# A change to a kernel

A Trainium2 kernel in raw Bass. Each change is traced through the code before it is run; then its result is given, and at the end why.

## The inputs

From the reference program:

~~~python
D_MODEL = 1024
BATCH = 1
SEQ = 512
DEPTH = 2
N_EVEN = (DEPTH + 1) // 2
N_ODD = DEPTH // 2
HG_HEADS = 4
HG_DK = 128
HG_DV = 128
HG_WIDTH = HG_HEADS * HG_DK
HG_CHUNK = 32
CV_CH = D_MODEL - HG_HEADS * HG_DV
CV_K = 31
IN_COLS = 4 * HG_WIDTH + 2 * CV_CH
POOL_WINDOWS = (2, 4, 8, 16)
POOL_GROUPS = len(POOL_WINDOWS)
POOL_CH = D_MODEL // POOL_GROUPS
MEM_LEN = 256
XA_HEADS = 4
XA_DH = D_MODEL // XA_HEADS
D_FF = -(-(8 * D_MODEL) // (3 * 256)) * 256
ALPHA = (2 * DEPTH) ** 0.25
BETA = (8 * DEPTH) ** -0.25
LN_EPS = 1e-5
RMS_EPS = 1e-6
N_A_LAYERS = DEPTH // 2
N_B_LAYERS = DEPTH - N_A_LAYERS
GLA_HEADS = 4
GLA_KEY_DIM = D_MODEL // 2
GLA_VAL_DIM = D_MODEL
GLA_HK = GLA_KEY_DIM // GLA_HEADS
GLA_HV = GLA_VAL_DIM // GLA_HEADS
GLA_GATE_RANK = 16
GLA_GATE_NORM = 16.0
GLA_CHUNK = 64
A_PROJ = 2 * GLA_KEY_DIM + 2 * GLA_VAL_DIM + GLA_GATE_RANK
SWA_HEAD_DIM = 64
SWA_Q_HEADS = D_MODEL // SWA_HEAD_DIM
SWA_GROUP = 8
SWA_KV_HEADS = SWA_Q_HEADS // SWA_GROUP
def setup_inputs(seed=0):
    out = dict(first_inputs(seed))
    for name, value in second_inputs(seed + 1).items():
        if name != "x":
            out[name + "_2"] = value
    return out
def setup_inputs(seed=0):
    import zlib
    import numpy as np
    out = dict(_drawn_inputs(seed))
    spreads = {}
    factors = {'lb_param': 4.502,
     'mem_ln_g': 8.0,
     'mem_ln_b': 3.469,
     'hg_norm_g': 8.0,
     'cv_b': 5.804,
     'cv_ln_g': 8.0,
     'cv_ln_b': 8.0,
     'pool_scale': 6.3,
     'a_onorm_2': 4.872,
     'kv_norm_2': 8.0,
     'b_sinks_2': 35.172,
     'ln_mlp_2': 3.784,
     'ln_final_2': 7.449}
    for name, (base, spread) in spreads.items():
        noise = np.random.default_rng([zlib.crc32(name.encode()), seed]).standard_normal(out[name].shape)
        drawn = base * np.exp(spread * noise) if base else spread * noise
        out[name] = __import__('jax').numpy.asarray(drawn.astype(out[name].dtype))
    for name, factor in factors.items():
        out[name] = (out[name] * factor).astype(out[name].dtype)
    return out
~~~

## The kernel

This version passes the check below. Parts that the changes do not touch are left out, as marked.

~~~python
import math
from contextlib import ExitStack
import numpy as np
import concourse.bass as bass
from concourse import mybir
F32 = mybir.dt.float32
F32R = mybir.dt.float32r
U32 = mybir.dt.uint32
ACT = mybir.ActivationFunctionType
ALU = mybir.AluOpType
AX = mybir.AxisListType
D, T, P = 1024, 512, 128
KT = D // P
TT = T // P
MEM = 256
MT = MEM // P
# ... lines 17 to 20 left out
HEADS = 4
# ... lines 22 to 31 left out
UNITS = {}
N_UNITS = 0
for _name, _n in STAGES:
    UNITS[_name] = N_UNITS
# ... lines 36 to 82 left out
FILL = {}
def side(n):
    return (n + (n > UNITS["skv"])) % 2
def plan_banks():
    used, full = [0] * 8, [0] * 8
    def fill(key, bank, unit=None):
        FILL[key] = (bank, used[bank], 0, unit, full[bank] + 1, 0)
        used[bank] += 1
        full[bank] += unit is None
# ... lines 92 to 95 left out
        for key, b, unit in fills:
# ... lines 97 to 102 left out
    def pair(stage, j):
        n = UNITS[stage] + j
        fill((stage, j, 0), 2 * side(n))
        fill((stage, j, 1), 2 * side(n) + 1, n)
# ... lines 107 to 117 left out
    def gla():
        for h in range(HEADS + 1):
# ... lines 120 to 122 left out
            for head in (0, 1) if h == 0 else (h + 1,):
                if head < HEADS:
                    fill(("gla", "scores", head), 4)
                    fill(("gla", "kend", head), 5)
            if h < HEADS:
                fill(("gla", "o", h, 0), 6)
# ... lines 129 to 152 stand in the diff
                step(j - 2)
            pair(stage, j)
        for s in range(2, steps):
# ... lines 156 to 204 left out
            c += k + 1
        for f in downs(name, "last", c):
            fill(*f)
# ... lines 208 to 214 stand in the diff
            pairs("mixo", 4)
        else:
            def pool_values(g):
# ... lines 218 to 269 left out
SUMMED = 2
POOL_TILES = 4 * KT
HG_FILLER = [("mk0", j) for j in range(4)] + [("mv0", j) for j in range(4)]
# ... lines 273 to 281 left out
        self.eng, self.sem, self.n, self.i, self.per = eng, sem, 0, None, 0
    def step(self, ins):
        ins.then_inc(self.sem, 1)
        self.n += 1
        return self.n
    def wait(self, n=None):
        self.eng.wait_ge(self.sem, at(self.i, self.per, self.n if n is None else n))
# ... lines 289 to 297 left out
    def next(self, name, k=1):
        self.n[name] = self.n.get(name, 0) + k
        self.eng.wait_ge(self.sems[name], self.n[name])
    def skip(self, name, k):
        self.n[name] = self.n.get(name, 0) + k
SIGNALS = [
    "first_hi", "first_lo",
    "x_hi",
    "tile_ready",
# ... lines 307 to 330 left out
def build(nc, x, mem, params, consts, table, w_gk2, sinks, w, out):
    scratch = nc.dram_tensor("rel_scratch", [16, P, 384], F32, kind="Internal").ap()
    with ExitStack() as ctx:
        def sb(stack, name, shape, dt=F32):
            return stack.enter_context(nc.sbuf_tensor(name, shape, dt))
        def new_sem(name):
            return ctx.enter_context(nc.semaphore(name))
        sem = {n: new_sem(n) for n in SIGNALS}
# ... lines 339 to 352 left out
        ident = sb(ctx, "ident", [P, P])
        ones = sb(ctx, "ones", [P, P])
# ... lines 355 to 362 left out
        rsum = sb(ctx, "rsum", [P, 2, TT])
        rsnk = sb(ctx, "rsnk", [P, 2, TT])
        rinv = sb(ctx, "rinv", [P, 2, TT])
        hdec = sb(ctx, "hdec", [P, 2, 16])
        hmask = gmask = sb(ctx, "mask", [P, P])
        nskb = sb(ctx, "nskb", [P, 16])
        eps = sb(ctx, "eps", [P, 1])
# ... lines 370 to 376 left out
        kend_hg = sb(alias, "kend_hg", [P, KT, T])[:, KT // 2:, :]
# ... lines 378 to 381 left out
        sum_x = sb(ctx, "sum_x", [P, T])
        sum_q = sb(ctx, "sum_q", [P, T])
        sq = sb(ctx, "sq", [P, 2, T])
        vh1 = sb(alias, "vh1", [P, D], F32R)
        alias.close()
        mean = sb(ctx, "mean", [P, T])
        rstd = sb(ctx, "rstd", [P, T])
# ... lines 389 to 391 left out
        mk = sb(first, "mk", [P, KT, MEM])
        vl0 = sb(alias, "vl0", [P, MT * D], F32R)
        alias.close()
        mv = sb(first, "mv", [P, MT * D])
        mixer = ExitStack()
        hb = sb(mixer, "hb", [P, HEADS, T])
        hk = sb(mixer, "hk", [P, HEADS, T])
        hq = sb(mixer, "hq", [P, HEADS, T])
# ... lines 400 to 406 stand in the diff
        mixer.close()
        mk1 = sb(first, "mk1", [P, KT, MEM])
        vl1 = sb(alias, "vl1", [P, MT * D], F32R)
# ... lines 410 to 468 left out
        bias = sb(swa_mem, "bias", [P, 16, 2 * P])
# ... lines 470 to 478 left out
        def bank(key):
            return banks[FILL[key][0]]
        def wait_full(eng, key, i=None):
            b, _, _, unit, n, per = FILL[key]
            if unit is None:
                eng.wait_ge(bank_full[b], at(i, per, n))
            else:
                eng.wait_ge(unit_used, at(i, per, unit + 1))
        def wait_free(eng, key, i=None):
            b, n, per = FILL[key][:3]
            if n:
                eng.wait_ge(bank_free[b], at(i, per, n))
        def wait_drained(eng, key, i=None):
            b, n, per = FILL[key][:3]
            eng.wait_ge(bank_free[b], at(i, per, n + 1))
        def free(ins, key):
            ins.then_inc(bank_free[FILL[key][0]], 1)
        def col(name, k=0):
            c = COL[name] + k
            return prm[:, c:c + 1]
        LN_TAIL = {"mixn0": "mix", "mixn1": "mix", "xan0": "xa", "xan1": "xa", "ffnn0": "ffn", "ffnn1": "ffn"}
        def pair_keys(stage, n=4):
# ... lines 501 to 573 left out
        def _(pe):
            seen = Seen(pe, sem)
            def mm(dst, a, b, start, stop):
                return pe.matmul(dst, a, b, start=start, stop=stop)
# ... lines 578 to 581 left out
            def full(ins, key):
                b, _, _, unit, _, _ = FILL[key]
                ins.then_inc(bank_full[b] if unit is None else unit_used, 1)
# ... lines 585 to 589 left out
                seen.next("tile_ready")
# ... lines 591 to 693 left out
            def mem_src(k):
                return memh[:, k, :], meml[:, k, :]
            def filler(stage):
                for j in range(2):
                    if stage[:2] == "mk":
# ... lines 699 to 787 stand in the diff
                    wait_free(pe, ("gla", "scores", h))
                    for t in range(TT):
                        a = slice(t * P, (t + 1) * P)
                        last = mm(bank(("gla", "scores", h))[:, a], gk[:, h, a], gq[:, h, a], True, True)
                    full(last, ("gla", "scores", h))
                    wait_free(pe, ("gla", "kend", h))
# ... lines 794 to 797 left out
                def within_chunks(h, half):
                    key = ("gla", "o", h, half)
                    wait_free(pe, key)
                    for s in range(2):
                        t = 2 * half + s
                        mm(bank(key)[:, s * 2 * P:(s + 1) * 2 * P], sum_x[:, t * P:(t + 1) * P],
                           gv[:, t, h * 2 * P:(h + 1) * 2 * P], s == 0, False)
                def state_steps(h, t):
                    for c in range(2):
                        if 2 * t + c == 2 * TT - 1:
                            continue
                        key = ("gla", "ds", h, 2 * t + c)
                        wait_free(pe, key)
                        r = slice(64 * c, 64 * c + 64)
                        full(mm(bank(key)[:, 0:2 * P], kT[r, t * P:(t + 1) * P],
                                gv[r, t, h * 2 * P:(h + 1) * 2 * P], True, True), key)
                def across_chunks(h, t):
                    key = ("gla", "o", h, t // 2)
                    for c in range(2):
# ... lines 817 to 819 left out
                        wait_drained(pe, ("gla", "ds", h, i - 1))
# ... lines 821 to 824 left out
                def feature_major(h):
                    for half in range(2):
                        wait_drained(pe, ("gla", "o", h, half))
                    for d in range(2):
                        key = ("gla", "oT", h, d)
                        wait_free(pe, key)
                        for t in range(TT):
                            last = pe.transpose(bank(key)[:, t * P:(t + 1) * P], osc[:, t, d * P:(d + 1) * P], ident[:, :])
                        full(last, key)
# ... lines 834 to 981 left out
            feature_unit("q", 1)
            token_half("v", 0, 0, xtile, TT)
            token_half("v", 0, 1, xtile, TT)
# ... lines 985 to 991 stand in the diff
                    pe.wait_ge(w_lo_ready, c + 1)
                    for m in range(2):
                        wait_free(pe, ("mixo", j, m))
                for k in tiles:
                    if ready:
                        ready(k)
                    for m in range(2):
                        last = mm3(bank(("mixo", j, m))[:, :], weights(c, k * 256 + m * P, P), xtile(k), k == 0, k == KT - 1)
# ... lines 1000 to 1005 stand in the diff
            mixed(0, range(4, KT), tile_ready)
            mixed(1, range(4, KT))
            feature_unit("mixo", 2)
# ... lines 1009 to 1145 left out
                    half_unit("sq", 1 + it // 4, it // 2 % 2, range(4 * (it % 2), 4 * (it % 2) + 4), ytile)
# ... lines 1147 to 1194 left out
            feature_unit("sq", 0, ytile, ready=tile_and_sums("r2"))
# ... lines 1196 to 1212 left out
        def _(act):
            seen = Seen(act, sem)
            steps = Tally(act, act_steps)
            def give(ins, name):
                ins.then_inc(sem[name], 1)
# ... lines 1218 to 1230 left out
            def drain(key, dst, src, func=ACT.Copy, i=None, **kw):
                wait_full(act, key, i)
                free(act.activation(dst, src, func, **kw), key)
            def drain_pair(stage, j, dst, n=T, func=ACT.Copy, **kw):
                for m in range(2):
                    drain((stage, j, m), dst(m), bank((stage, j, m))[:, 0:n], func, **kw)
# ... lines 1237 to 1240 left out
            def high(k, src, scale=None, dst=None):
                kw = {} if scale is None else {"scale": scale}
                give(act.activation((xh if dst is None else dst)[:, k, :], src, ACT.Copy, **kw), "x_hi")
# ... lines 1244 to 1247 left out
            def root_mean_square(key, n):
                wait_full(act, key)
                free(act.activation(rstd[:, :], bank(key)[:, :], ACT.Ln, scale=1.0 / n, bias=eps[:, :]), key)
                wait_drained(act, key)
                give(act.activation(rstd[:, :], rstd[:, :], ACT.Exp, scale=-0.5), "rstd_ready")
# ... lines 1253 to 1320 left out
            def chunks(name, final_squares=True):
# ... lines 1322 to 1326 left out
                def up(tag, c, chunk, i=None):
                    if not (gate and tag == "first"):
                        split_hi(c + 1, i, per)
                    if gate:
                        for m in range(2):
                            key = (name, tag, "g", m)
                            drain(key, sil[:, m, :], bank(key)[:, :], ACT.Silu, i)
                        split_hi(c + 2, i, per)
                    for m in range(2):
# ... lines 1336 to 1338 left out
                        else:
                            act.wait_ge(sem["hf_ready"], at(i, 4, 2 * (base - 2 * FFN_CHUNKS + chunk) + m + 1))
# ... lines 1341 to 1362 left out
                for k in range(KT):
                    wait_drained(act, (name, "last", "d", k))
                    if name == "mlp0":
                        high(k, xs[:, k, :], col("kvn", k))
                    else:
# ... lines 1368 to 1437 stand in the diff
                    if h == 0:
                        seen.next("b_ready", HEADS)
                    if h:
                        seen.next("kq_ready")
                        wait_full(act, ("gla", "kend", h - 1))
                    give(act.activation(geb[:, :], gb[:, h, :], ACT.Exp, scale=1.0 / 16.0), "eb_ready")
                    give(act.activation(genb[:, :], gb[:, h, :], ACT.Exp, scale=-1.0 / 16.0), "eb_ready")
                def scaled_rows(h, half):
# ... lines 1446 to 1448 left out
                    for s in range(2):
                        t = 2 * half + s
                        last = act.activation(osq[:, s, :], bank(key)[:, s * 2 * P:(s + 1) * 2 * P], ACT.Square,
                                              accum_out=rsum[:, h % 2, t:t + 1])
                    steps.step(last)
                    steps.wait()
                    steps.step(act.activation(r, rsum[:, h % 2, 2 * half:2 * half + 2], ACT.Ln, scale=1.0 / (2 * P), bias=eps[:, :]))
                    steps.wait()
                    steps.step(act.activation(r, r, ACT.Exp, scale=-0.5))
                    steps.wait()
# ... lines 1459 to 1463 left out
                def outputs(h):
                    for d in range(2):
                        wait_drained(act, ("gla", "oT", h, d))
                        high(2 * h + d, mh[:, h % 2, d, :])
                prepare(0)
                last_values()
                for h in range(HEADS):
                    drain(("gla", "kend", h), kT[:, :], bank(("gla", "kend", h))[:, :])
# ... lines 1472 to 1487 left out
            def cross_attention(l):
                name = f"xa{l}"
                def step(h):
# ... lines 1491 to 1499 left out
                    if h < HEADS:
                        seen.next("rowmax_ready")
                        for t in range(TT):
                            key = (name, "s", h, t // 2)
                            last = act.activation(pr[:, h % 2, t, :], bank(key)[:, (t % 2) * MEM:(t % 2 + 1) * MEM], ACT.Exp,
                                                  bias=rmax[:, h % 2, t:t + 1], accum_out=rsum[:, h % 2, t:t + 1])
# ... lines 1506 to 1523 left out
            act.activation(w_hi[:, 0, UNIT // 2:], w_raw[:, 0, UNIT // 2:], ACT.Copy).then_inc(w_hi_ready, 1)
            for k in range(4, KT):
                if k % 2 == 0:
                    act.wait_ge(x_loaded[k // 2 + 1], 16)
# ... lines 1528 to 1534 stand in the diff
            split_hi(U + 2)
            split_hi(U + 3)
            drain_pair("ag1", 0, lambda m: cacc[:, 2 + m, :], func=ACT.Sigmoid)
# ... lines 1538 to 1556 left out
            drain_pair("q", 0, lambda m: hq[:, m, :])
# ... lines 1558 to 1562 left out
            steps.wait()
            give(act.activation(memh[:, :, :].rearrange("p k t -> p (k t)"), mk[:, :, :].rearrange("p k t -> p (k t)"), ACT.Copy), "memn_ready")
            drain_pair("q", 1, lambda m: hq[:, 2 + m, :])
# ... lines 1566 to 1568 left out
            def values_out():
                for t in range(TT):
                    drain(("v", 0, t), hv[:, t, :], bank(("v", 0, t))[:, :])
            split_hi(UNITS["v"] + 1)
            split_hi(UNITS["v"] + 2)
            def conv_squares():
# ... lines 1575 to 1582 stand in the diff
                steps.step(act.activation(cacc[:, k, :], cacc[:, k, :], ACT.Silu, scale=col("cv_g", k), bias=col("cv_lb", k)))
                steps.wait()
                high(4 + k, cacc[:, k, :])
            act.preload_act_table_set("natural_log_exp_and_others")
            residual(pair_keys("mixo"), UNITS["mixo"], 4, None, first=1)
            for l in range(2):
# ... lines 1589 to 1591 left out
                queries_ahead(lambda j: j and split_hi(UNITS[f"xq{l}"] + j + 1),
                              lambda j: drain_pair(f"xq{l}", j, lambda m: qf[:, 2 * j + m, :], scale=0.0625),
# ... lines 1594 to 1600 left out
                if l == 0:
                    n = UNITS[FILLER["ffnn0"]] + 2
                    seen.skip("tile_ready", POOL_TILES)
                    def values_out(g):
                        for half in range(2):
                            key = ("pool", "z", g, half)
                            drain(key, zt[:, g, 2 * half:2 * half + 2, :],
                                  bank(key)[:, :].rearrange("p (t n) -> p t n", t=2))
                    def scaled(k):
                        seen.next("tile_ready")
# ... lines 1611 to 1725 left out
        def _(dve):
# ... lines 1727 to 1729 left out
            def give(ins, name):
                ins.then_inc(sem[name], 1)
                made[name] = made.get(name, 0) + 1
# ... lines 1733 to 1749 left out
            def rest(k, src, gain=None, hi=None, lo=None):
                h, l = (xh if hi is None else hi)[:, k, :].bitcast(F32), (xl if lo is None else lo)[:, k, :]
                seen.next("x_hi")
                if gain is None:
                    return dve.tensor_tensor(l, src, h, ALU.subtract)
                return dve.scalar_tensor_tensor(l, src, gain, h, ALU.mult, ALU.subtract)
# ... lines 1756 to 1766 left out
            def add_to_sums(k, has_mean, x_at, tiles=KT, late=SUMMED):
                if k == 0 or k >= tiles - late:
                    return
                if has_mean:
                    add_to_sum_x(k, x_at)
                add_to_sum_q(k, tiles, late)
# ... lines 1773 to 1796 left out
                            give(rest(k, xs[:, k, :], col(gain, k), yh, yl), "tile_ready")
                        sums_behind(k, keys, has_mean, 0 if gain else 1)
                    for k in () if not gain or j == n_units - 1 else (2 * j, 2 * j + 1):
                        give(rest(k, xs[:, k, :], col(gain, k), yh, yl), "tile_ready")
# ... lines 1801 to 1860 left out
                give(rest(k, xs[:, k, :]), "tile_ready")
# ... lines 1862 to 1932 left out
            def conv_taps(pair):
                done = [0, 0]
                for j in range(TAPS):
                    for m in range(2):
# ... lines 1937 to 1939 left out
                        if j == 0:
                            ins = dve.tensor_scalar(a, u, wj, col("cv_b", ct), ALU.mult, ALU.add)
                        else:
                            dve.wait_ge(dve_steps, done[m])
                            ins = dve.scalar_tensor_tensor(a, u, wj, a, ALU.mult, ALU.add)
# ... lines 1945 to 1949 left out
            conv = {"it": iter(())}
            def taps(n):
# ... lines 1952 to 2051 stand in the diff
                def prepare(h):
                    dec = hdec[:, h % 2, 0:8]
                    seen.next("eb_ready", 2)
# ... lines 2055 to 2057 left out
                    steps.wait()
# ... lines 2059 to 2061 left out
                def state_steps(h, t):
                    for c in range(2):
# ... lines 2064 to 2067 left out
                        src = bank(key)[:, 0:2 * P]
                        to = gs[:, ((i + 1) % 8) * 2 * P:((i + 1) % 8 + 1) * 2 * P]
# ... lines 2070 to 2072 left out
                        else:
                            wait_drained(dve, ("gla", "ds", h, i - 1))
# ... lines 2075 to 2082 left out
                def outputs(h):
                    for d in range(2):
                        give(rest(2 * h + d, mh[:, h % 2, d, :]), "tile_ready")
                def masked_scores(h):
                    key = ("gla", "scores", h)
                    wait_full(dve, key)
                    free(dve.copy_predicated(sum_x[:, :].rearrange("p (t s) -> p t s", t=TT),
                                             gmask[:, :].bitcast(U32).unsqueeze(1).broadcast_to([P, TT, P]),
                                             bank(key)[:, :].rearrange("p (t s) -> p t s", t=TT)), key)
# ... lines 2092 to 2110 left out
            def cross_attention(l):
                name = f"xa{l}"
                def step(h, unit=None):
# ... lines 2114 to 2131 left out
                    if h < HEADS:
# ... lines 2133 to 2138 left out
                        steps.wait()
# ... lines 2140 to 2154 left out
                give(rest(k, xs[:, k, :]), "tile_ready")
# ... lines 2156 to 2158 left out
                give(rest(k, xs[:, k, :]), "tile_ready")
            dve.wait_ge(w_hi_ready, 1)
            first_rest(slice(UNIT // 2, UNIT)).then_inc(w_lo_ready, 1)
            for k in range(4, KT):
                give(rest(k, xs[:, k, :]), "tile_ready")
# ... lines 2164 to 2166 left out
            steps.wait()
            steps.step(dve.tensor_tensor(lbm[:, :], lbm[:, :], lbp[:, 2, :], ALU.max))
            steps.wait()
# ... lines 2170 to 2172 left out
            steps.wait()
            steps.step(dve.tensor_tensor(lbm[:, :], lbm[:, :], lbs[:, 2, :], ALU.add))
            steps.wait()
            steps.step(dve.reciprocal(lbm[:, :], lbm[:, :]))
            steps.wait()
            steps.step(dve.tensor_tensor(lb0[:, :], lbs[:, 0, :], lbm[:, :], ALU.mult))
# ... lines 2179 to 2185 stand in the diff
                    wait_full(dve, key)
                    wait_drained(dve, (gates, 0, m))
# ... lines 2188 to 2190 left out
            def memory_sums():
# ... lines 2192 to 2195 left out
                steps.wait()
# ... lines 2197 to 2200 left out
                steps.wait()
# ... lines 2202 to 2235 left out
            steps.wait()
# ... lines 2237 to 2250 left out
                wait_drained(dve, ("q", j, 1))
            dve.wait_ge(hmask_loaded, 16)
            def clear_kpad():
# ... lines 2254 to 2261 stand in the diff
            residual(pair_keys("mixo"), UNITS["mixo"], 4, True, ALPHA, first=1)
            for l in range(2):
                stage = FILLER[f"mixn{l}"]
# ... lines 2265 to 2488 left out
~~~

## The check

Each version is built for the chip and then run in the instruction-level simulator with its race detector on. The run must end, and the outputs must be finite and agree with the reference within bounds. A version can fail by a data race, a semaphore race, a deadlock, NaN or inf, wrong values, a read of memory that it has not written, or a refusal by the build. The simulator fills memory that was never written with NaN and refuses most reads of bytes that still belong to an earlier tile. The race detector takes semaphore waits and drains, with what follows from them, as order. Queue order serves between TensorE's matmuls and transposes, except in the row-tile case below; on another engine it does not order a compute instruction's write after an earlier compute instruction's read, whatever the distance. It also counts as data races, when nothing orders them, two engines on one PSUM bank and 32-partition quadrant, reads included; two matmuls from different row tiles of one tiling mode into one bank and quadrant; and two Pool instructions in which different Q7 cores both read or both write the same 16 partitions, the cores being counted from each operand's start partition. A wait on an engine's compute instruction covers its earlier compute instructions. Most reads of SBUF or PSUM bytes last written under another tensor's name are refused, padding included.

## Change 1, to the kernel above

~~~diff
--- before.py
+++ after.py
@@ -129,24 +129,28 @@
                 fill(("gla", "o", h, 1), 7)
                 for i in range(2 * TT - 1):
                     fill(("gla", "ds", h, i), i % 4)
-    def linear_attention(name, filler):
+    def recurrence():
         for h in range(HEADS):
-            fill((name, "scores", h), 4)
-            fill((name, "kend", h), 5)
-            if filler and filler[2 * h][0] == "mk0":
-                pair(*filler[2 * h])
-            elif filler:
+            if h == 0:
+                fill(("hg", "scores", 0), 4)
+                fill(("hg", "kend", 0), 5)
+            fill(("hg", "o", h), 6 + h % 2)
+            fill(("hg", "ds", h, 0), 4)
+            fill(("hg", "ds", h, 1), 5)
+            if h < 2:
+                pair("mk0", 2 * h)
+            else:
                 token_pair("mv0", h - 2, MT)
             if h:
-                fill((name, "ssq", h - 1), 6 + (h - 1) % 2)
-            fill((name, "o", h, 0), 6 + h % 2)
-            fill((name, "ds", h, 0), 4)
-            fill((name, "ds", h, 1), 5)
-            if filler and filler[2 * h + 1][0] == "mk0":
-                pair(*filler[2 * h + 1])
-            fill((name, "ds", h, 2), 4)
-            fill((name, "ds", h, 3), 5)
-        fill((name, "ssq", HEADS - 1), 6 + (HEADS - 1) % 2)
+                fill(("hg", "oT", h - 1), 6 + (h - 1) % 2)
+            fill(("hg", "ds", h, 2), 4)
+            fill(("hg", "ds", h, 3), 5)
+            if h < 2:
+                pair("mk0", 2 * h + 1)
+            if h + 1 < HEADS:
+                fill(("hg", "scores", h + 1), 4)
+                fill(("hg", "kend", h + 1), 5)
+        fill(("hg", "oT", HEADS - 1), 4)
     def queries_ahead(stage, step, steps):
         for j in range(4):
             if j >= 2:
@@ -208,7 +212,7 @@
     pairs("ag0", 1), pairs("a0", 1), pairs("ag1", 1), pairs("f", 2)
     norm("memn")
     pairs("g", 2), pairs("a1", 1), pairs("q", 2), token_pair("v", 0, TT)
-    linear_attention("hg", HG_FILLER)
+    recurrence()
     norm("cvn")
     for l in range(2):
         if l == 0:
@@ -400,7 +404,7 @@
         hv = sb(mixer, "hv", [P, TT, HEADS * P])
         hg = sb(mixer, "hg", [P, HEADS, T])
         cacc = sb(mixer, "cacc", [P, 4, T])
-        hs = sb(mixer, "hs", [P, 8 * P])
+        hs = sb(mixer, "hs", [P, 15 * P])
         heb = sb(mixer, "heb", [P, T])
         henb = sb(mixer, "henb", [P, T])
         cu = sb(mixer, "cu", [P, 2, TAPS - 1 + T])
@@ -699,89 +703,73 @@
                         feature_unit(stage, j, mem_src, MEM)
                     else:
                         token_half(stage, 0, j, mem_src, MT)
-            def linear_attention(name, chunk, q, k, states, kend, kpad, v_at, dv, filler):
-                cpt = P // chunk
-                slots = 8
-                w_ = dv * P
+            def recurrence():
                 def unit(j):
-                    if filler:
-                        stage, jj = filler[j]
-                        if stage == "mk0":
-                            feature_unit(stage, jj, mem_src, MEM)
-                        else:
-                            token_half(stage, jj // 2, jj % 2, mem_src, MT)
-                def square_sum(h):
-                    key = (name, "ssq", h)
-                    seen.next("osq_ready")
-                    wait_free(pe, key)
-                    for d in range(dv):
-                        last = mm(bank(key)[:, :], ones[:, :], sq[:, 1 - d, :], d == 0, d == dv - 1)
-                    full(last, key)
+                    stage, jj = HG_FILLER[j]
+                    if stage == "mk0":
+                        feature_unit(stage, jj, mem_src, MEM)
+                    else:
+                        token_half(stage, jj // 2, jj % 2, mem_src, MT)
                 def open_head(h):
                     seen.next("kq_ready")
-                    wait_free(pe, (name, "scores", h))
+                    wait_free(pe, ("hg", "scores", h))
                     for t in range(TT):
                         a = slice(t * P, (t + 1) * P)
-                        last = mm(bank((name, "scores", h))[:, a], k[:, h, a], q[:, h, a], True, True)
-                    full(last, (name, "scores", h))
-                    wait_free(pe, (name, "kend", h))
+                        last = mm(bank(("hg", "scores", h))[:, a], hk[:, h, a], hq[:, h, a], True, True)
+                    full(last, ("hg", "scores", h))
+                    wait_free(pe, ("hg", "kend", h))
                     for t in range(TT):
                         a = slice(t * P, (t + 1) * P)
-                        last = pe.transpose(bank((name, "kend", h))[:, a], kend[:, a], ident[:, :])
-                    full(last, (name, "kend", h))
+                        last = pe.transpose(bank(("hg", "kend", h))[:, a], henb[:, a], ident[:, :])
+                    full(last, ("hg", "kend", h))
+                def within_chunks(h):
+                    wait_drained(pe, ("hg", "scores", h))
+                    wait_free(pe, ("hg", "o", h))
+                    for t in range(TT):
+                        a = slice(t * P, (t + 1) * P)
+                        mm(bank(("hg", "o", h))[:, a], sum_x[:, a], hv[:, t, h * P:(h + 1) * P], t == 0, False)
+                def state_steps(h, t):
+                    key = ("hg", "ds", h, t)
+                    wait_free(pe, key)
+                    for c in range(4 if t < TT - 1 else 3):
+                        last = mm(bank(key)[:, c * P:(c + 1) * P], kend_hg[:, t, c * P:(c + 1) * P],
+                                  hv[:, t, h * P:(h + 1) * P], True, True)
+                    full(last, key)
+                def across_chunks(h):
+                    key = ("hg", "o", h)
+                    for t in range(TT):
+                        wait_drained(pe, ("hg", "ds", h, t))
+                        for c in range(4):
+                            i = 4 * t + c
+                            if i == 0:
+                                continue
+                            last = mm(bank(key)[32 * c:32 * c + 32, t * P:(t + 1) * P], hq[:, h, i * 32:(i + 1) * 32],
+                                      hs[:, (i - 1) * P:i * P], False, t == TT - 1)
+                    full(last, key)
+                def feature_major(h):
+                    key = ("hg", "oT", h)
+                    wait_drained(pe, ("hg", "o", h))
+                    wait_free(pe, key)
+                    for t in range(TT):
+                        a = slice(t * P, (t + 1) * P)
+                        last = pe.transpose(bank(key)[:, a], rstd[:, a], ident[:, :])
+                    full(last, key)
+                open_head(0)
                 for h in range(HEADS):
-                    open_head(h)
+                    within_chunks(h)
+                    wait_drained(pe, ("hg", "kend", h))
+                    state_steps(h, 0)
+                    state_steps(h, 1)
                     unit(2 * h)
                     if h:
-                        square_sum(h - 1)
-                    wait_drained(pe, (name, "scores", h))
-                    for d in range(dv):
-                        wait_free(pe, (name, "o", h, d))
-                        for t in range(TT):
-                            a = slice(t * P, (t + 1) * P)
-                            mm(bank((name, "o", h, d))[:, a], v_at(t, h * w_ + d * P, P), sum_x[:, a], t == 0, False)
-                    wait_drained(pe, (name, "kend", h))
-                    def state_steps(t):
-                        key = (name, "ds", h, t)
-                        wait_free(pe, key)
-                        for c in range(cpt):
-                            if t * cpt + c == T // chunk - 1:
-                                break
-                            last = mm(bank(key)[:, c * w_:(c + 1) * w_], kpad[:, t, c * P:(c + 1) * P],
-                                      v_at(t, h * w_, w_), True, True)
-                        full(last, key)
-                    def across_chunks(t):
-                        wait_drained(pe, (name, "ds", h, t))
-                        for c in range(t * cpt, (t + 1) * cpt):
-                            if c == 0:
-                                continue
-                            a = slice(c * chunk, (c + 1) * chunk)
-                            for d in range(dv):
-                                s = (c % slots) * w_ + d * P
-                                end = c == T // chunk - 1
-                                last = mm(bank((name, "o", h, d))[:, a], states[:, s:s + P], q[:, h, a], False, end)
-                                if end:
-                                    full(last, (name, "o", h, d))
-                        if t == 1 and filler:
-                            last.then_inc(sem["inter_done"], 1)
-                    if filler:
-                        state_steps(0)
-                        state_steps(1)
-                        unit(2 * h + 1)
-                        across_chunks(0)
-                        state_steps(2)
-                        across_chunks(1)
-                        state_steps(3)
-                    else:
-                        for t in range(TT):
-                            state_steps(t)
-                        across_chunks(0)
-                        across_chunks(1)
-                    across_chunks(2)
-                    across_chunks(3)
-                if filler:
-                    square_sum(HEADS - 1)
-                return square_sum
+                        feature_major(h - 1)
+                    state_steps(h, 2)
+                    state_steps(h, 3)
+                    unit(2 * h + 1)
+                    if h + 1 < HEADS:
+                        open_head(h + 1)
+                    across_chunks(h)
+                return feature_major
             def gated_attention():
                 def open_head(h):
                     seen.next("kq_ready")
@@ -985,7 +973,7 @@
             pe.wait_ge(ident_loaded, 16)
             seen.next("mem_ready")
             wait_drained(pe, ("v", 0, 3))
-            linear_attention("hg", 32, hq, hk, hs, henb, kend_hg, lambda t, c, n: hv[:, t, c:c + n], 1, HG_FILLER)
+            last_of_mixer = recurrence()
             def mixed(j, tiles, ready=None):
                 c = UNITS["mixo"] + j
                 if tiles[0] == 0:
@@ -1000,6 +988,7 @@
                         if k == KT - 1:
                             full(last, ("mixo", j, m))
             mixed(0, range(0, 3), tile_ready)
+            last_of_mixer(HEADS - 1)
             layer_norm_sums("cvn", lambda k: cacc[:, k, :], lambda k: pe.wait_ge(sem["conv_ready"], k + 1), 4, all_tiles=True)
             mixed(0, range(3, 4), tile_ready)
             mixed(1, range(0, 4))
@@ -1368,70 +1357,71 @@
                         square(k, xs[:, k, :])
                         if name == "ffn1" and k == KT - 2:
                             split_hi(UNITS["gq"])
-            def linear_attention(name, chunk, b_, eb, kend, kpad, scale, dv, out_tile, filler, last_values, before_last=None):
+            def recurrence():
                 def prepare(h):
                     if h == 0:
                         seen.next("b_ready", HEADS)
                     if h:
                         seen.next("kq_ready")
-                        wait_full(act, (name, "kend", h - 1))
-                    give(act.activation(eb[:, :], b_[:, h, :], ACT.Exp, scale=scale), "eb_ready")
-                    give(act.activation(kend[:, :], b_[:, h, :], ACT.Exp, scale=-scale), "eb_ready")
+                        wait_full(act, ("hg", "kend", h - 1))
+                    give(act.activation(heb[:, :], hb[:, h, :], ACT.Exp), "eb_ready")
+                    give(act.activation(henb[:, :], hb[:, h, :], ACT.Exp, scale=-1.0), "eb_ready")
                 def unit(j):
-                    if filler:
-                        stage, jj = filler[j]
-                        c = UNITS[stage] + jj
-                        split_hi(c + 1)
-                        if stage == "mk0":
-                            drain_pair(stage, jj, lambda m: mk[:, 2 * jj + m, :], MEM)
-                        else:
-                            for t in range(MT * (jj % 2)):
-                                f = t * D + jj // 2 * T
-                                drain((stage, jj // 2, t), mv[:, f:f + T], bank((stage, jj // 2, t))[:, :])
-                def finish(h):
-                    root_mean_square((name, "ssq", h), dv * P)
-                def outputs(h):
-                    for d in range(dv):
-                        seen.next("y_ready")
-                        high(dv * h + d, out_tile(h, d))
-                prepare(0)
-                last_values()
-                seen.next("kpad_ready")
-                for h in range(HEADS):
-                    key = (name, "kend", h)
+                    stage, jj = HG_FILLER[j]
+                    c = UNITS[stage] + jj
+                    split_hi(c + 1)
+                    if stage == "mk0":
+                        drain_pair(stage, jj, lambda m: mk[:, 2 * jj + m, :], MEM)
+                    else:
+                        for t in range(MT * (jj % 2)):
+                            f = t * D + jj // 2 * T
+                            drain((stage, jj // 2, t), mv[:, f:f + T], bank((stage, jj // 2, t))[:, :])
+                def padded_keys(h):
+                    key = ("hg", "kend", h)
                     wait_full(act, key)
-                    for c in range(P // chunk):
-                        r = slice(c * chunk, (c + 1) * chunk)
-                        last = act.activation(kpad[r, :, c * P:(c + 1) * P],
+                    for c in range(4):
+                        r = slice(c * 32, (c + 1) * 32)
+                        last = act.activation(kend_hg[r, :, c * P:(c + 1) * P],
                                               bank(key)[r, :].rearrange("p (t n) -> p t n", t=TT), ACT.Copy)
                     free(last, key)
+                def scaled_rows(h):
+                    key = ("hg", "o", h)
+                    r = rinv[:, h % 2, :]
+                    wait_full(act, key)
+                    for t in range(TT):
+                        a = slice(t * P, (t + 1) * P)
+                        last = act.activation(mean[:, a], bank(key)[:, a], ACT.Square, accum_out=rsum[:, h % 2, t:t + 1])
+                    steps.step(last)
+                    steps.wait()
+                    steps.step(act.activation(r, rsum[:, h % 2, :], ACT.Ln, scale=1.0 / P, bias=eps[:, :]))
+                    steps.wait()
+                    steps.step(act.activation(r, r, ACT.Exp, scale=-0.5))
+                    steps.wait()
+                    for t in range(TT):
+                        a = slice(t * P, (t + 1) * P)
+                        last = act.activation(rstd[:, a], bank(key)[:, a], ACT.Copy, scale=rinv[:, h % 2, t:t + 1])
+                    free(last, key)
+                def outputs(h):
+                    seen.next("y_ready")
+                    high(h, hq[:, h, :])
+                prepare(0)
+                values_out()
+                seen.next("kpad_ready")
+                padded_keys(0)
+                for h in range(HEADS):
                     unit(2 * h)
-                    if h >= 2 and not filler:
-                        outputs(h - 2)
-                    if h and filler:
-                        finish(h - 1)
                     if h + 1 < HEADS:
                         prepare(h + 1)
                     else:
                         seen.next("kq_ready")
-                    if h and not filler:
-                        finish(h - 1)
-                    if h and filler:
+                    if h:
                         outputs(h - 1)
                     unit(2 * h + 1)
-                    for d in range(dv):
-                        wait_full(act, (name, "o", h, d))
-                        last = act.activation(sq[:, 1 - d, :], bank((name, "o", h, d))[:, :], ACT.Square)
-                    give(last, "osq_ready")
-                    for d in range(dv):
-                        drain((name, "o", h, d), out_tile(h, d), bank((name, "o", h, d))[:, :])
-                if filler:
-                    split_hi(UNITS["mixo"] + 1)
-                else:
-                    outputs(HEADS - 2)
-                finish(HEADS - 1)
-                if before_last:
-                    before_last()
+                    if h + 1 < HEADS:
+                        padded_keys(h + 1)
+                    scaled_rows(h)
+                split_hi(UNITS["mixo"] + 1)
+                conv_squares()
                 outputs(HEADS - 1)
             def gated_attention(last_values):
                 def prepare(h):
@@ -1528,7 +1518,7 @@
                 high(k, xs[:, k, :])
             seen.next("lbd_ready")
             give(act.activation(lbs[:, :, :], lbs[:, :, :], ACT.Exp), "lbe_ready")
-            sga = hs[:, :].rearrange("p (m t) -> p m t", m=2)
+            sga = hs[:, 0:2 * T].rearrange("p (m t) -> p m t", m=2)
             U = UNITS["ag0"]
             split_hi(U + 1)
             drain_pair("ag0", 0, lambda m: sga[:, m, :], func=ACT.Sigmoid)
@@ -1575,8 +1565,7 @@
                 for k in range(4):
                     seen.next("conv_ready")
                     square(k, cacc[:, k, :])
-            linear_attention("hg", 32, hb, heb, henb, kend_hg, 1.0, 1, lambda h, d: hq[:, h, :], HG_FILLER,
-                             values_out, conv_squares)
+            recurrence()
             mean_stats("cvn", 512)
             for k in range(4):
                 seen.next("zn_ready")
@@ -1952,100 +1941,73 @@
                 for _ in range(n):
                     if next(conv["it"], 0) == 0:
                         return
-            def linear_attention(name, chunk, q, k, b_, eb, kend, mask, states, dv, out_tile, gate_at, gain_at, filler, after_first=None, before_last=None):
-                cpt = P // chunk
-                nch = T // chunk
-                slots = 8
-                w_ = dv * P
+            def recurrence():
                 def prepare(h):
-                    dec = hdec[:, h % 2, 0:nch]
+                    dec = hdec[:, h % 2, :]
                     seen.next("eb_ready", 2)
-                    dve.tensor_tensor(q[:, h, :], q[:, h, :], eb[:, :], ALU.mult)
-                    steps.step(dve.tensor_copy(dec, eb[:, :].rearrange("p (c t) -> p c t", t=chunk)[:, :, chunk - 1]))
-                    steps.step(dve.tensor_tensor(k[:, h, :], k[:, h, :], kend[:, :], ALU.mult))
+                    dve.tensor_tensor(hq[:, h, :], hq[:, h, :], heb[:, :], ALU.mult)
+                    steps.step(dve.tensor_copy(dec, heb[:, :].rearrange("p (c t) -> p c t", t=32)[:, :, 31]))
+                    steps.step(dve.tensor_tensor(hk[:, h, :], hk[:, h, :], henb[:, :], ALU.mult))
                     steps.wait()
-                    give(dve.tensor_tensor(kend[:, :].rearrange("p (c t) -> p c t", t=chunk),
-                                           k[:, h, :].rearrange("p (c t) -> p c t", t=chunk),
-                                           dec.unsqueeze(2).broadcast_to([P, nch, chunk]), ALU.mult), "kq_ready")
+                    give(dve.tensor_tensor(henb[:, :].rearrange("p (c t) -> p c t", t=32),
+                                           hk[:, h, :].rearrange("p (c t) -> p c t", t=32),
+                                           dec.unsqueeze(2).broadcast_to([P, 16, 32]), ALU.mult), "kq_ready")
                 def unit(j):
-                    if filler:
-                        stage, jj = filler[j]
-                        split_lo(UNITS[stage] + jj + 1)
+                    stage, jj = HG_FILLER[j]
+                    split_lo(UNITS[stage] + jj + 1)
+                def masked_scores(h):
+                    key = ("hg", "scores", h)
+                    wait_full(dve, key)
+                    free(dve.copy_predicated(sum_x[:, :].rearrange("p (t s) -> p t s", t=TT),
+                                             hmask[:, :].bitcast(U32).unsqueeze(1).broadcast_to([P, TT, P]),
+                                             bank(key)[:, :].rearrange("p (t s) -> p t s", t=TT)), key)
                 def state_steps(h, t):
-                    key = (name, "ds", h, t)
-                    dec = hdec[:, h % 2, :]
+                    key = ("hg", "ds", h, t)
                     wait_full(dve, key)
-                    n = min(cpt, nch - 1 - t * cpt)
-                    for c in range(n):
-                        i = t * cpt + c
-                        src = bank(key)[:, c * w_:(c + 1) * w_]
-                        to = states[:, ((i + 1) % slots) * w_:((i + 1) % slots + 1) * w_]
-                        if t == 2 and c == n - 1 and nch > slots:
-                            seen.next("inter_done")
+                    for i in range(4 * t, min(4 * t + 4, 4 * TT - 1)):
+                        src, to = bank(key)[:, i % 4 * P:(i % 4 + 1) * P], hs[:, i * P:(i + 1) * P]
                         if i == 0:
                             ins = dve.tensor_copy(to, src)
                         else:
-                            ins = dve.scalar_tensor_tensor(to, states[:, (i % slots) * w_:(i % slots + 1) * w_],
-                                                           dec[:, i:i + 1], src, ALU.mult, ALU.add)
-                        if c == n - 1:
+                            ins = dve.scalar_tensor_tensor(to, hs[:, (i - 1) * P:i * P], hdec[:, h % 2, i:i + 1], src,
+                                                           ALU.mult, ALU.add)
+                        if i % 4 == 3 or i == 4 * TT - 2:
                             free(ins, key)
                             wait_drained(dve, key)
                         else:
                             steps.step(ins)
                             steps.wait()
                 def normed(h):
-                    seen.next("rstd_ready")
-                    for d in range(dv):
-                        o = out_tile(h, d)
-                        steps.step(dve.tensor_tensor(o, o, rstd[:, :], ALU.mult))
-                        steps.wait()
-                        give(dve.scalar_tensor_tensor(o, o, gain_at(h, d), gate_at(h, d), ALU.mult, ALU.mult), "y_ready")
+                    key = ("hg", "oT", h)
+                    wait_full(dve, key)
+                    dve.scalar_tensor_tensor(hq[:, h, :], bank(key)[:, :], col("hg_g", h), hg[:, h, :],
+                                             ALU.mult, ALU.mult).then_inc(sem["y_ready"], 1)
+                    made["y_ready"] = made.get("y_ready", 0) + 1
                 def outputs(h):
-                    for d in range(dv):
-                        give(rest(dv * h + d, out_tile(h, d)), "tile_ready")
+                    give(rest(h, hq[:, h, :]), "tile_ready")
                 prepare(0)
-                if after_first:
-                    after_first()
+                clear_kpad()
+                taps(6)
+                masked_scores(0)
                 for h in range(HEADS):
-                    key = (name, "scores", h)
-                    wait_full(dve, key)
-                    free(dve.copy_predicated(sum_x[:, :].rearrange("p (t s) -> p t s", t=TT),
-                                             mask.bitcast(U32).unsqueeze(1).broadcast_to([P, TT, P]),
-                                             bank(key)[:, :].rearrange("p (t s) -> p t s", t=TT)), key)
-                    if h == 0:
-                        taps(10)
                     unit(2 * h)
                     taps(2)
-                    if h >= 2 and not filler:
-                        outputs(h - 2)
-                    taps(2)
-                    if h + 1 < HEADS and not filler:
-                        prepare(h + 1)
                     state_steps(h, 0)
-                    if h and filler:
-                        normed(h - 1)
                     state_steps(h, 1)
-                    if h and filler:
-                        outputs(h - 1)
-                    if not filler:
-                        state_steps(h, 2)
-                        state_steps(h, 3)
-                        if h:
-                            normed(h - 1)
-                        continue
                     if h + 1 < HEADS:
                         prepare(h + 1)
+                    taps(3)
+                    if h:
+                        normed(h - 1)
+                        outputs(h - 1)
                     state_steps(h, 2)
                     state_steps(h, 3)
                     unit(2 * h + 1)
-                    taps(3)
-                if filler:
-                    taps(2)
-                else:
-                    outputs(HEADS - 2)
+                    taps(4)
+                    if h + 1 < HEADS:
+                        masked_scores(h + 1)
                 taps(99)
-                if before_last:
-                    before_last()
+                add_to_sums(1, False, lambda k: cacc[:, k, :], 4)
                 normed(HEADS - 1)
                 outputs(HEADS - 1)
             def gated_attention():
@@ -2179,7 +2141,7 @@
             steps.wait()
             steps.step(dve.tensor_scalar(lb1[:, :], lb0[:, :], -1.0, 1.0, ALU.mult, ALU.add))
             split_lo(UNITS["ag0"] + 1)
-            sga = hs[:, :].rearrange("p (m t) -> p m t", m=2)
+            sga = hs[:, 0:2 * T].rearrange("p (m t) -> p m t", m=2)
             def conv_input(stage, gates, src):
                 for m in range(2):
                     key = (stage, 0, m)
@@ -2254,8 +2216,7 @@
                 taps(4)
                 wait_full(dve, ("v", 0, 3))
                 give(dve.memset(kend_hg, 0.0), "kpad_ready")
-            linear_attention("hg", 32, hq, hk, hb, heb, henb, hmask[:, :], hs, 1, lambda h, d: hq[:, h, :],
-                             lambda h, d: hg[:, h, :], lambda h, d: col("hg_g", h), HG_FILLER, clear_kpad, lambda: add_to_sums(1, False, lambda k: cacc[:, k, :], 4))
+            recurrence()
             own("conv_ready")
             split_lo(UNITS["mixo"] + 1)
             normalise("cvn", 512, lambda k: cacc[:, k, :], 4, lambda k: give(rest(4 + k, cacc[:, k, :]), "tile_ready"))
~~~

### Trace

1. Hunks in order.
- Plan: `recurrence()` fills scores/kend (banks 4, 5), one `o` per head (6 + h%2), ds 0..3 (4, 5), mk0/mv0 pairs, and new `oT` entries in 6 + (h-1)%2, the last in bank 4. The call is renamed.
- Space: `hs` grows from 8 to 15 blocks of P.
- TensorE: token-major `o`, state matmuls into column tiles, `feature_major` transposes of `rstd`. `osq_ready` and `inter_done` go. The last transpose moves behind `mixed(0, range(0, 3))`.
- ScalarE: `padded_keys`, `scaled_rows` (writes `mean`, `rsum`, `rinv`, `rstd`), `outputs`. `root_mean_square` is no longer used here.
- VectorE: `masked_scores`, `state_steps` on 15 slots, `normed` reading bank `oT`. The `sga` views become `hs[:, 0:2 * T]`.

2. Does the plan's order match TensorE's? Head 0 in the plan: scores0 (4), kend0 (5), o0 (6), ds0 (4), ds1 (5), mk0 0, ds2 (4), ds3 (5), mk0 1, scores1 (4), kend1 (5). TensorE runs `open_head(0)`, `within_chunks(0)`, `state_steps` 0 and 1, `unit(0)`, `state_steps` 2 and 3, `unit(1)`, `open_head(1)`. In head 1, oT0 comes after unit 2 and before ds2 in both. For h = 2, `token_pair("mv0", 0, MT)` stands at unit 4, and the ordinary units stay in banks 0..3. The orders agree.

3. Shapes and indices. `state_steps` on VectorE writes slot i for i = 0..14 from bank block i%4. Across chunks, chunk i = 4t+c reads `hs[:, (i - 1) * P:i * P]`: chunk 1 reads slot 0, chunk 15 reads slot 14. The output `[32 * c:32 * c + 32]` starts at 0/32/64/96, matching M = 32, with K = 128, so all of these use the full row height and no second row tile exists. `sga` needs 2*T = 1024 columns, and 15*128 = 1920 holds them.

4. Accumulation. `within_chunks` starts with `t == 0`, which clears the bits of the whole bank in all four quadrants. Tiles 1..3 find clear bits and overwrite, and the later matmuls add. Chunk 0 has no state and keeps its within-chunk value. The arithmetic is [token, value], and four transposes bring it back to [value, token].

5. Is `hs` overwritten for the next head while TensorE still reads it, now that `inter_done` is gone? VectorE's first write for h+1 follows `wait_full(dve, ("hg", "ds", h+1, 0))`. TensorE issues that fill after `across_chunks(h)`, and matmuls complete in program order. Closed.

6. Is `rstd` rewritten by `scaled_rows(h)` under the transposes of h-1? ScalarE first waits for o(h) full. `feature_major(h - 1)` stands ahead of `across_chunks(h)` on TensorE, so its reads are covered. In the other direction, `wait_drained(pe, ("hg", "o", h))` covers the writes of `rstd`.

7. `sum_x` and `kend_hg`: `masked_scores(h+1)` waits for scores(h+1), and `padded_keys(h+1)` for kend(h+1). Both come after every use by head h in TensorE order. `henb` is rewritten by ScalarE only after `wait_full(act, ("hg", "kend", h - 1))`. `heb` is rewritten after `kq_ready`, which follows its VectorE readers. `hdec` alternates by h%2, so `prepare(h + 1)` before ds2 does not touch the current decays.

8. ScalarE's own chain: Square to Ln, Ln to Exp, Exp to the scaled Copy each have `steps.step` and `steps.wait()`. `rinv` of the same parity is reused two heads later, behind waits on later ScalarE instructions.

9. `normed(h)` writes `hq[:, h, :]` after oT(h) is full. TensorE's readers of `hq` in `across_chunks(h)` come before that transpose. `y_ready` then orders ScalarE's `high`, and `x_hi` orders `rest`.

10. Who returns the `oT` banks? `fill` gives every key a slot: `used[bank] += 1`, and `wait_free` demands that many increments of `bank_free`. `o` is returned by `free(last, key)` in `scaled_rows`, ds by `free(ins, key)`, scores by `masked_scores`, kend by `padded_keys`. The only consumer of oT is `normed`, whose instruction ends in `.then_inc(sem["y_ready"], 1)`. It contains no `free`. ScalarE's `outputs` takes `y_ready` and calls `high`, again without `free`. For oT, TensorE's `full` raises `bank_full` only. All three `recurrence` bodies are printed in whole, so no left-out line of them supplies it.

11. Run bank 6 with B fills and B frees before the stage. o0: needs B, met; freed in `scaled_rows(0)`, giving B+1. oT0: needs B+1, met in head 1; VectorE reads it and raises `y_ready`; the count stays B+1. o2: FILL holds B+2, so `within_chunks(2)` executes `wait_free(pe, ("hg", "o", 2))` for B+2.

12. Can another increment of bank 6 supply it? o1 lives in bank 7; scores, kend and ds in 4 and 5; mk0 and mv0 in 0..3. The next bank 6 free would be o2's own, which needs its matmuls. The norm fills lie behind TensorE's queue. TensorE stays at that wait, ScalarE stops for later TensorE results, and VectorE stops at ds(2, 0) full. Bank 7 would meet the same at o3.

13. Is anything else certain before this? Heads 0 and 1 proceed: scores1 needs ds2 of head 0 freed, which happens; kq_ready for head 1 comes from `prepare(1)`. `hs` adds 7*128*4 = 3584 bytes per partition; the whole total cannot be formed because the allocations are partly left out, so a space refusal is only possible.

14. Weighing: buffer reuse closes through full and drained waits, and no race was found in heads 0 and 1. The missing return of the oT bank stops TensorE at head 2 on every schedule. The forecast is a deadlock.

Verdict before the run: it deadlocks (chance of passing: 4 in 100).

### Result

The version deadlocked.

~~~text
DeadlockException: Deadlock detected!
simulate(): machine quiescent with 26 timeline(s) still parked — deadlock:
  Core 0: DVE waits for PE, PE waits for ACT, ACT waits for DVE.
  The program has branches, so an instruction said to be still to come may never run.
  Core 0: DVE is stuck at I-9763 (TensorCopy, kernel.py:1970): bank_full4 (Sem172) is 7 and must be >= 8. PE I-1138 (Matmult, kernel.py:581) would
~~~

## Trying a fix

Steps 10 to 12 name it. DVE's bank_full4 wait, 7 against 8, fits ds(2, 0), the eighth bank 4 fill counted within the stage; PE would be at o2's bank 6 wait, ACT at y_ready. `normed` must free oT; ACT can await that free, as in gla.

~~~diff
--- before.py
+++ after.py
@@ -1403,5 +1403,5 @@
                     free(last, key)
                 def outputs(h):
-                    seen.next("y_ready")
+                    wait_drained(act, ("hg", "oT", h))
                     high(h, hq[:, h, :])
                 prepare(0)
@@ -1981,7 +1981,6 @@
                     key = ("hg", "oT", h)
                     wait_full(dve, key)
-                    dve.scalar_tensor_tensor(hq[:, h, :], bank(key)[:, :], col("hg_g", h), hg[:, h, :],
-                                             ALU.mult, ALU.mult).then_inc(sem["y_ready"], 1)
-                    made["y_ready"] = made.get("y_ready", 0) + 1
+                    free(dve.scalar_tensor_tensor(hq[:, h, :], bank(key)[:, :], col("hg_g", h), hg[:, h, :],
+                                                  ALU.mult, ALU.mult), key)
                 def outputs(h):
                     give(rest(h, hq[:, h, :]), "tile_ready")
~~~

Each of the four oT fills now gets one return, in bank 6, 7 or 4, so o2 and o3 can start. ACT's drained wait orders `high` after the same write that `y_ready` covered, and both sides of `y_ready` leave together. A left-out absolute count of `y_ready`, or a race in heads 2 and 3 that the deadlock hid, remains the main risk; a pass is likely. Chance of passing: 85 in 100.

The patched version passed the check.

The pass confirms that, with bank `oT` returned, heads 2 and 3 complete and nothing hidden behind the deadlock fails the check; the patched version was not run on a chip. The patch cures the fault: `wait_drained` waits on the same write as `y_ready` did, so no overlap and no part of the change is given up. That ds(2, 0) is the eighth count assumed that no bank 4 fill is counted in the left-out plan lines before the stage.

## Why change 1 failed

The deciding rule is one free per planned fill. It comes from the code: `fill` stores `used[bank]` and raises it, and `wait_free` demands that many increments of `bank_free`. Before the change, the `ssq` key held this place in banks 6 and 7, and `root_mean_square` freed it. A chip would hang too, since the semaphore wait can never be met.

The trace in hindsight. The forecast was right. Step 10 decided it, by asking who frees `oT` and reading all three bodies. Step 11's count holds: B+1 frees against B+2 at `o` of head 2.

Step 12 is false in "ScalarE stops for later TensorE results". The message has ACT waiting for DVE, and in the code `outputs(1)` needs `y_ready` from `normed(1)`, which VectorE has not reached. Its words on VectorE, "stops at ds(2, 0) full", fit the TensorCopy.

The space doubt in step 13 is settled: the version was built and simulated. The closures on `hs`, `rstd` and `kend_hg` fit the patched version, which keeps those lines. For `hq`, step 9's order through `y_ready` is now given by the wait on the drained `oT` bank. Bank 7 stopping at head 3 was not run.

To carry over. When a change adds a planned fill to a counted bank, or replaces the consumer that used to free it, find the one instruction that increments `bank_free` for that key, and count up to the next fill of the same bank.
